# A change to a kernel

A Trainium2 kernel in Tile. Each change is traced through the code before it is run; then its result is given, and at the end why.

## The inputs

From the reference program:

~~~python
D_MODEL = 2048
BATCH = 1
SEQ = 256
DEPTH = 2
GRID_W = 64
CTX_LEN = 256
HD = 64
H_A = 8
D_A = H_A * HD
H_B = 12
HKV_B = 4
D_B = H_B * HD
KV_B = HKV_B * HD
H_C = 6
NOPE_C = 128
ROPE_DIM = 64
QK_C = NOPE_C + ROPE_DIM
V_C = 128
D_C = H_C * V_C
Q_LORA = 768
KV_LORA = 512
D_MIX = D_A + D_B + D_C
N_IN = 3 * D_A + D_B + 2 * KV_B + Q_LORA + KV_LORA + ROPE_DIM + D_MIX
NA_ROWS = 8
NA_COLS = 16
SW_WINDOW = 128
SW_BLOCK = 128
Q_BLOCK = 128
ROPE_BASE = 10000.0
ADA_SCALE = 0.5
EPS = 1e-6
NEG_INF = -1e30
DEPTH_2 = 1
MEM_LEN = 256
SG_CHUNK = 128
SG_GROUPS = 8
SG_WIDTH = D_MODEL // 2
SG_GROUP_DIM = SG_WIDTH // SG_GROUPS
GLA_HEADS = 4
GLA_DK = D_MODEL // 2
GLA_DV = D_MODEL
GLA_HEAD_K = GLA_DK // GLA_HEADS
GLA_HEAD_V = GLA_DV // GLA_HEADS
GLA_GATE_RANK = 16
GLA_TAU = 16.0
GLA_CHUNK = 64
GLA_LOG_DECAY_MIN = -1.0
XA_HEADS = 4
XA_HEAD_DIM = 128
XA_WIDTH = XA_HEADS * XA_HEAD_DIM
D_FF = 5632
CONV_WIDTH = 3
_drawn_inputs = setup_inputs
def setup_inputs(seed=0):
    out = dict(first_inputs(seed))
    for name, value in second_inputs(seed + 1).items():
        if name != "x":
            out[name + "_2"] = value
    return out
def setup_inputs(seed=0):
    import zlib
    import numpy as np
    out = dict(_drawn_inputs(seed))
    spreads = {}
    factors = {'norm_w': 8.0,
     'b_ada': 8.0,
     'qn_a': 8.0,
     'kn_a': 8.0,
     'rpb_a': 8.0,
     'qn_b': 8.0,
     'kn_b': 8.0,
     'sink_b': 8.0,
     'qa_norm': 8.0,
     'kva_norm': 8.0,
     'w_qb': 2.855,
     'qn_c': 8.0,
     'kn_c': 8.0,
     'sg_ln_b_2': 64.0,
     'ffn_conv_b_2': 31.608,
     'pre_norm_mix_2': 7.51,
     'sg_ln_g_2': 8.0,
     'sg_b_2': 8.0,
     'gla_w_gate2_2': 8.0,
     'gla_b_gate_2': 24.45,
     'gla_norm_g_2': 8.0,
     'post_norm_mix_2': 8.0,
     'pre_norm_xa_2': 8.0,
     'mem_norm_g_2': 8.0,
     'post_norm_xa_2': 8.0,
     'pre_norm_ffn_2': 8.0,
     'post_norm_ffn_2': 8.0}
    for name, (base, spread) in spreads.items():
        noise = np.random.default_rng([zlib.crc32(name.encode()), seed]).standard_normal(out[name].shape)
        drawn = base * np.exp(spread * noise) if base else spread * noise
        out[name] = __import__('jax').numpy.asarray(drawn.astype(out[name].dtype))
    for name, factor in factors.items():
        out[name] = (out[name] * factor).astype(out[name].dtype)
    return out
~~~

## The kernel

This version passes the check below. Parts that the changes do not touch are left out, as marked.

~~~python
import math
from contextlib import ExitStack
import numpy as np
import concourse.bass as bass
import concourse.tile as tile
from concourse import mybir
from concourse._compat import with_exitstack
from concourse.masks import make_identity
F32 = mybir.dt.float32
F32R = mybir.dt.float32r
AF = mybir.ActivationFunctionType
OP = mybir.AluOpType
# ... lines 13 to 16 left out
D = 2048
NKT = D // 128
# ... lines 19 to 44 left out
def _cs(name, n):
    CS[name] = (sum(v[1] for v in CS.values()), n)
# ... lines 47 to 49 left out
NCS = sum(v[1] for v in CS.values())
def constants():
    out = np.zeros((128, NCS), np.float32)
    p = np.arange(128)
    def put(name, v):
        a, n = CS[name]
        out[:, a:a + n] = v
    put("flip", (p[:, None] // 64 == p[None] // 64) & (p[:, None] % 64 == 63 - p[None] % 64))
    qc, kc = 63 - p % 64, np.arange(64)
    st = np.clip(qc - 8, 0, 48)
    put("amask", np.where((kc[None] >= st[:, None]) & (kc[None] < st[:, None] + 16), 0.0, NEG))
    put("bm0", np.where(p[None] <= p[:, None], 0.0, NEG))
    put("bm1", np.where(p[None] >= p[:, None], 0.0, NEG))
# ... lines 63 to 66 left out
    ang = np.concatenate([ar, ar, ac, ac], -1).astype(np.float32)
    sgn = np.repeat(np.float32([-1, 1, -1, 1]), 16)
    put("cos", np.cos(ang).astype(np.float32).reshape(2, 128, 64).transpose(1, 0, 2).reshape(128, 128))
    put("sin", (np.sin(ang).astype(np.float32) * sgn).reshape(2, 128, 64).transpose(1, 0, 2).reshape(128, 128))
    same = p[:, None] // 64 == p[None] // 64
    put("tri", same & (p[:, None] <= p[None]))
    put("stri", same & (p[:, None] > p[None]))
    return out
_Z = [[(4160 + 512 * j, 512)] for j in range(4)]
_N512 = lambda n, first=0: [[(first + 512 * j, 512)] for j in range(n)]
CHUNKS = {
# ... lines 78 to 85 stand in the diff
    "xa_wq_2": (D, _N512(1)), "xa_wk_2": (D, _N512(1)), "xa_wv_2": (D, _N512(1)), "xa_wo_2": (512, _N512(4)),
    "ffn_w_up_2": (D, [[(256 * b, 256), (DFF + 256 * b, 256)] for b in range(22)]),
    "ffn_w_down_2": (DFF, _N512(4)),
}
for _l in range(2):
    CHUNKS[f"w_qb{_l}"] = (768, [[(384 * j, 384)] for j in range(3)])
    CHUNKS[f"w_kvb{_l}"] = (512, _N512(3))
    CHUNKS[f"w_out{_l}"] = (D, _N512(4))
PARTS = [(0, 2), (2, 2), (4, 4), (8, 4), (12, 4)]
def packed(name, w):
    rows, chunks = CHUNKS[name]
    out = []
    for ch in chunks:
        x = np.concatenate([w[:, c:c + n] for c, n in ch], axis=1)
        out.append(x.reshape(rows // 256, 2, 128, -1).transpose(0, 2, 1, 3).ravel())
    return np.concatenate(out)
def packed_ada(w):
    x = w[0].reshape(16, 128, 3, D)
    out = [x[:, :, :2, 128 * k0:128 * (k0 + n)].ravel() for k0, n in PARTS]
    for l, n in [(0, n) for n in range(8, 12)] + [(1, n) for n in range(12)]:
        out.append(w[l][:, 512 * n:512 * n + 512].ravel())
    return np.concatenate(out)
class Weights:
    def __init__(self, ap, name):
        self.ap, self.at, o = ap, {}, 0
        rows, chunks = CHUNKS[name]
        for ch in chunks:
            self.at[tuple(ch)] = o
            o += rows * sum(n for _, n in ch)
    def block(self, k0, pieces):
        n = sum(m for _, m in pieces)
        return n, bass.AP(tensor=self.ap.tensor, offset=self.ap.offset + self.at[tuple(pieces)] + k0 * 128 * n,
# ... lines 118 to 120 left out
        self.T, self.n, self.make, self.per, self.units = T, n, make, 512 // T, []
# ... lines 122 to 139 left out
class K:
    rate = urate = 1.0
    lag, lag2 = (wait,), ()
    def __init__(self, ctx, tc, a):
# ... lines 144 to 148 left out
        self.const = ctx.enter_context(tc.tile_pool(name="const", bufs=1))
        self.str = ctx.enter_context(tc.tile_pool(name="stream", bufs=3))
        self.up = ctx.enter_context(tc.tile_pool(name="units", bufs=1))
        self.sm = ctx.enter_context(tc.tile_pool(name="small", bufs=8))
        self.ps = ctx.enter_context(tc.tile_pool(name="psum", bufs=1, space=bass.MemoryType.PSUM))
# ... lines 154 to 158 left out
        self.ident = self.const.tile([128, 128], F32, name="ident")
# ... lines 160 to 164 left out
    def v(self, name, i=0, n=1):
        a = VT[name][0] + i
        return self.vt[:, a:a + n]
# ... lines 168 to 173 left out
    def U(self, name, dt=F32):
        return self.up.tile([128, 512], dt, name=self.name(name), tag="U", bufs=UNITS)
# ... lines 176 to 179 left out
    def psum(self, tag, name="p"):
        return self.ps.tile([128, 512], F32, name=self.name(f"{name}{tag}"), tag=tag,
                            bufs={"d": 4, "s": 2, "t": 1, "o": 1}[tag])
    def small(self, n=16):
        return self.sm.tile([128, 16], F32, name=self.name("sm"), tag="s", bufs=40)[:, :n]
    def push(self, *stages):
        self.jobs.append((self.asked, list(stages)))
    def urge(self, first, then=()):
        new = [*first, *([wait] * HOLD if then else []), *then]
        self.urgent += new
        self.asked += len(new)
# ... lines 191 to 221 left out
    def rstd(self, ss, n, count):
        nc = self.nc
        ms, r = self.small(n), self.small(n)
# ... lines 225 to 227 left out
    def copy(self, out, in_, scale=None):
        nc = self.nc
        self.alt = (self.alt + 1) % 3
        if self.alt:
            if scale is None:
                nc.scalar.activation(out, in_, AF.Copy)
            elif isinstance(scale, float):
                nc.scalar.activation(out, in_, AF.Copy, scale=scale)
            else:
                nc.scalar.activation(out, in_, AF.Identity, scale=scale)
        elif scale is None:
            nc.vector.tensor_copy(out, in_)
        else:
            nc.vector.tensor_scalar(out, in_, scale, None, op0=OP.mult)
    def split(self, hi, lo, src):
        self.nc.scalar.activation(hi, src, AF.Copy)
        self.nc.vector.tensor_sub(lo, src, hi.bitcast(F32))
    def halves(self, src, new=None):
        hi, lo = (new or self.U)("hi", dt=F32R), (new or self.U)("lo", dt=F32R)
        n = src.shape[-1]
        self.split(hi[:, :n], lo[:, :n], src)
        return hi, lo
    def w(self, name):
        return Weights(self.a[name], name)
    def weights(self, w, k0, pieces):
        nc = self.nc
        raw = self.str.tile([128, 2, 512], F32, name=self.name("raw"), tag="raw", bufs=3)
        n, src = w.block(k0, pieces)
        nc.sync.dma_start(raw[:, :, :n], src)
        out = []
        for j in range(2):
            hi = self.str.tile([128, 512], F32R, name=self.name("hi"), tag="hi", bufs=4)
            lo = self.str.tile([128, 512], F32R, name=self.name("lo"), tag="lo", bufs=4)
# ... lines 261 to 267 stand in the diff
        for i in range(0, len(kts), 2):
            ks = kts[i:i + 2]
            wt = self.weights(w, ks[0], pieces)
            for (hi, lo), kt in zip(wt, ks):
# ... lines 272 to 283 stand in the diff
        nt = sum(p[1] for p in pieces) // 128
        banks = [self.psum("d", what) for _ in range(-(-nt // per))]
        for k0 in range(0, nk, 2):
            for j, (hi, lo) in enumerate(self.weights(w, k0, pieces)):
                kt = k0 + j
                xh, xl = act.part(kt, 0), act.part(kt, 1)
                for c in range(nt):
                    s = slice(c * 128, c * 128 + 128)
                    p = banks[c // per][:, c % per * T:c % per * T + T]
                    nc.tensor.matmul(p, lhsT=hi[:, s], rhs=xh, start=kt == 0 and c % per == 0, stop=False,
                                     skip_group_check=True)
                    nc.tensor.matmul(p, lhsT=hi[:, s], rhs=xl, start=False, stop=False, skip_group_check=True)
                    nc.tensor.matmul(p, lhsT=lo[:, s], rhs=xh, start=False, stop=kt == nk - 1, skip_group_check=True)
                self.tick()
        evac(banks)
    def sumsq(self, tiles):
        nc = self.nc
        ss, out = self.small(len(tiles)), self.small(1)
        for i, t in enumerate(tiles):
            scr = self.temp("scr")
            nc.scalar.activation(scr[:, :t.shape[-1]], t, AF.Square, accum_out=ss[:, i:i + 1])
# ... lines 305 to 308 left out
    def unit(self, T, ks, src, gain=None, rb=None, shift=None, new=None):
        nc = self.nc
        n = len(ks) * T
        pt = self.psum("s", "tr")
        for j, kt in enumerate(ks):
            for t in range(T // 128):
                o = j * T + t * 128
                nc.tensor.transpose(pt[:, o:o + 128], src(kt, t), self.ident)
# ... lines 317 to 330 left out
    def rows(self, r, out):
        nc = self.nc
        n = 128 * len(r)
        pt = self.psum("t", "rb")
# ... lines 335 to 339 left out
    def normT(self, X, gain, shift=None, ss=None, now=False):
        T = 128 * len(X)
# ... lines 342 to 354 left out
    def scores(self, qk, nk, bias=None, mask=None, sink=None):
# ... lines 356 to 370 left out
        P = self.temp("P", tag="P", bufs=3)
# ... lines 372 to 378 left out
    def turn(self, P, nk, PT, q):
        pt = self.psum("t", "pT")
# ... lines 381 to 387 left out
    def values(self, parts, nk):
        nc = self.nc
        po = self.psum("o", "o")
# ... lines 391 to 397 left out
class Block1(K):
# ... lines 399 to 408 left out
    def finish_ada(self, l, k0, n):
        nc = self.nc
        t = self.adaT[l]
        for s in range(2):
            sh, sc = t[:, 0, s, k0:k0 + n], t[:, 1, s, k0:k0 + n]
# ... lines 414 to 416 left out
    def ada_pe(self, k0, n, cst, done):
# ... lines 418 to 420 left out
        st = {}
# ... lines 422 to 438 left out
        def end():
            sb = self.temp("ada")
            nc.scalar.activation(sb[:, :W], st[0][:, :W], AF.Copy)
            pt = self.psum("t", "ada")
# ... lines 443 to 452 left out
    def ada_steps(self, l, n, streams):
        nc = self.nc
        w = self.a["w_ada"]
        st = {}
# ... lines 457 to 472 left out
        def end():
            pt = self.psum("t", "ad")
# ... lines 475 to 478 left out
            k0, ns = n % 4 * 4, len(streams)
# ... lines 480 to 487 left out
    def gate(self, l, s, n):
        nc = self.nc
        t = self.adaT[l]
        pt = self.psum("t", "gate")
# ... lines 492 to 498 left out
    def rope_tables(self, l):
# ... lines 500 to 507 left out
        for i, n in enumerate(("qb", "kb", "qc", "kc")):
# ... lines 509 to 515 left out
            for t in range(2):
                for h in range(2):
                    nc.gpsimd.tensor_tensor(So[:, t, :, h], sv[:, t, :, h], gv[:, :, 1 - h], op=OP.mult)
# ... lines 519 to 524 left out
        nc.vector.tensor_scalar(self.nsink, self.sink, -1.0, None, op0=OP.mult)
    def rope(self, out, x, which, t):
        nc = self.nc
        C, S = self.rt[which]
        H = x.shape[1]
        tmp = self.temp("rt")[:, :H * 64]
        hs = x.ap[1][0]
        sw = bass.AP(tensor=x.tensor, offset=x.offset + 16, ap=[list(x.ap[0]), [hs, H], [32, 2], [-16, 2], [1, 16]])
        nc.vector.tensor_tensor(tmp.rearrange("p (n b h d) -> p n b h d", n=H, b=2, h=2), sw,
                                S[:, t].rearrange("p (b h d) -> p b h d", b=2, h=2)[:, None].to_broadcast(
                                    [128, H, 2, 2, 16]), op=OP.mult)
        nc.vector.tensor_tensor(out, x, C[:, None, t].to_broadcast([128, H, 64]), op=OP.mult)
        nc.gpsimd.tensor_tensor(out, out, tmp.rearrange("p (n d) -> p n d", n=H), op=OP.add)
    def head_rstd(self, x, dim, extra=None):
        nc = self.nc
        H, d = x.shape[1], x.shape[2]
        sv = self.temp("sq")[:, :H * d].rearrange("p (n d) -> p n d", n=H)
        nc.scalar.activation(sv, x, AF.Square)
        ss = self.small(H)
        nc.vector.tensor_reduce(ss, sv, op=OP.add, axis=AX.X)
        if extra is not None:
            nc.vector.tensor_scalar(ss, ss, extra, None, op0=OP.add)
# ... lines 547 to 552 stand in the diff
        per = 512 // W
        def go(i0):
            u = self.U("T")
            pt = self.psum("s", "toT")
            for i in range(i0, min(i0 + per, len(rows))):
                b = (i - i0) * W
                for t in cols:
                    nc.tensor.transpose(pt[:, b + t * 128:b + t * 128 + 128], rows[i](t), self.ident)
                for s in range(2):
                    if 2 * s in cols:
                        a = slice(b + s * 256, b + s * 256 + 256)
                        self.copy(u[:, a], pt[:, a], scales[i](s))
                put(i, u[:, b:b + W])
        return [lambda i0=i0: go(i0) for i0 in range(0, len(rows), per)]
    def layer(self, l, h, hl, hcols, qcols, x_get, x_put):
        nc, a = self.nc, self.a
        both = hcols == qcols
        w_in = self.w(f"w_in{l}")
        KTS = list(range(NKT))
# ... lines 572 to 587 stand in the diff
            self.copy(V["va", t], ps)
        def vb_part(t, ps):
            if ("vb", t // 2) not in V:
                V["vb", t // 2] = self.U("vb")
            self.copy(V["vb", t // 2][:, t % 2 * 256:t % 2 * 256 + 256], ps)
        def cq_part(o):
            def f(t, ps):
                x = self.B("cqx", bufs=4, cols=256) if o == 0 else self.N("cq")
                self.copy(x[:, :ps.shape[-1]], ps)
                N.setdefault(("cq", t), []).append(x[:, :ps.shape[-1]])
            return f
        def ckv_part(o):
            def f(t, ps):
                n = min(512 - o, ps.shape[-1])
                if ("ckv", t) not in N:
                    N["ckv", t] = [self.N("ckv")]
                self.copy(N["ckv", t][0][:, o:o + n], ps[:, :n])
                if n < ps.shape[-1]:
                    N["kpe", t] = self.B("kpe", bufs=4, cols=64)
                    self.copy(N["kpe", t], ps[:, n:])
            return f
        def multi(*fs):
            def f(t, ps):
                o = 0
                for n, g in fs:
# ... lines 613 to 665 stand in the diff
            n = sum(x.shape[-1] for x in N[seg, cols[0]])
            def norm(t):
                xs = N.pop((seg, t))
                r = self.rstd(self.sumsq(xs), 1, n)
                for x in xs:
                    nc.vector.tensor_scalar(x, x, r, None, op0=OP.mult)
                src[t] = [x[:, k:k + 128] for x in xs for k in range(0, x.shape[-1], 128)]
            self.urge([lambda t=t: norm(t) for t in cols])
            Tl = 128 * len(cols)
            pl = 512 // Tl
            lora[seg] = Act(Tl, n // 128, lambda u: self.unit(
                Tl, [u * pl + i for i in range(pl)], lambda kt, t: src[cols[t]][kt],
                lambda kt, s: self.v(f"{gname}{l}", kt)))
        def proc_kpe():
            def go(t):
                x = N.pop(("kpe", t))
                kss[t] = self.B("kss", bufs=4, cols=1)
                nc.scalar.activation(self.temp("sq")[:, :64], x, AF.Square, accum_out=kss[t])
                kpr[t] = self.B("kpr", bufs=4, cols=64)
                if t < 2:
                    self.rope(kpr[t][:, None, :], x[:, None, :], "kc", t)
                else:
                    nc.vector.tensor_tensor(kpr[t], x, self.kcg, op=OP.mult)
            self.urge([lambda t=t: go(t) for t in hcols])
        def keys(s):
            return (0, 512, (0, 1, 2, 3)) if s == 0 else (256, 256, (2, 3))
        def job_ab(g, m, s):
            k0, nk, kts = keys(s)
            PTs, P = {}, {}
            def first(hd, q):
# ... lines 696 to 702 stand in the diff
                        rp = a["rp"]
                        for r in range(2):
                            base = ((l * 8 + hd) * 15 + 7 - (2 * t + r)) * 128
                            nc.gpsimd.dma_start(Hv[64 * r:64 * r + 64], bass.AP(
                                tensor=rp.tensor, offset=rp.offset + base, ap=[[1, 64], [128, 4], [1, 64]]))
                        nc.gpsimd.tensor_tensor(Hv, Hv, self.c("amask")[:, None, :].to_broadcast([128, 4, 64]),
# ... lines 709 to 721 stand in the diff
                self.turn(P.pop((hd, q)), nk, PTs[hd], q)
            def val(hd, kt):
                if g == "a":
                    return V["va", kt][:, hd * 64:hd * 64 + 64]
                o = kt % 2 * 256 + hd // 3 * 64
                return V["vb", kt // 2][:, o:o + 64]
            def end():
                po = self.values([(64 * i, PTs[2 * m + i], [val(2 * m + i, kt) for kt in kts]) for i in range(2)], nk)
                ct = m if g == "a" else 4 + m
                self.copy(Y(ct)[:, 256 * s:256 * s + 256], po)
                ready.add((ct, s))
            for hd in (2 * m, 2 * m + 1):
                for q in range(2):
                    st = [lambda hd=hd, q=q: first(hd, q), *self.lag, lambda hd=hd, q=q: second(hd, q)]
                    self.push(*st, *([*self.lag2, end] if hd % 2 and q else []))
        def job_c(hd, s):
            k0, nk, kts = keys(s)
            j, po = hd // 2, hd % 2 * 64
            st, P = {}, {}
            def first(q):
                tt = slice((2 * s + q) * 128, (2 * s + q) * 128 + 128)
                ks = slice(k0, k0 + nk)
                P[q] = self.scores([(Q["c", hd][:, tt], KK["c", hd][:, ks]),
                                    (Q["cr", j][po:po + 64, tt], KK["cr", j][po:po + 64, ks])], nk)
            def second(q):
                if q == 0:
                    st[0] = self.PT(nk)
                self.turn(P.pop(q), nk, st[0], q)
            def end():
                vs = [V[kt // 2, j][:, kt % 2 * 256 + hd % 2 * 128:kt % 2 * 256 + hd % 2 * 128 + 128] for kt in kts]
                p = self.values([(0, st[0], vs)], nk)
                ct = 10 + hd
                o = ct % per * T + 256 * s
                nc.vector.tensor_mul(Y(ct)[:, 256 * s:256 * s + 256], p, Zu[ct // per][:, o:o + 256])
                ready.add((ct, s))
            self.push(lambda: first(0), *self.lag, lambda: second(0))
            self.push(lambda: first(1), *self.lag, lambda: second(1), *self.lag2, end)
        def z_chunk(ct0):
            def evac(banks):
                for i, p in enumerate(banks):
                    u = ct0 // per + i
                    if u * per >= 10:
                        Zu[u] = self.U("Z")
                        nc.scalar.activation(Zu[u], p, AF.Silu)
                        continue
                    assert all((u * per + k, s) in ready for k in range(per) for s in streams)
                    x = self.temp("sz")
# ... lines 769 to 796 stand in the diff
            lora_norm("cq", qcols, "qa_norm")
            dn([(3584, 288)], hcols, ckv_part(0), "ckv")
            dn([(3872, 288)], hcols, ckv_part(288), "ckv")
            lora_norm("ckv", hcols, "kva_norm")
            proc_kpe()
            z_chunk(12)
# ... lines 803 to 825 stand in the diff
            z_chunk(8)
        qsc = 192.0 ** -0.5
        wq, wk = self.w(f"w_qb{l}"), self.w(f"w_kvb{l}")
        def c_put(kind, j):
            def put(i, x):
                (Q if kind == "q" else KK)[("c", 2 * j + i) if i < 2 else ("cr", j)] = x
            return put
        def c_q(j):
            self.dense(lora["cq"], list(range(6)), wq, [(384 * j, 384)], qcols, to_nat("qc"), what=f"L{l}qc")
            src = {}
            xs = {t: N.pop(("qc", t)) for t in qcols}
            def norm(t):
                x = src[t] = xs[t]
                xv = x[:, :384].rearrange("p (n d) -> p n d", n=2)
                r = self.head_rstd(xv, 192)
                o = x[:, 384:512].rearrange("p (n d) -> p n d", n=2)
                y = self.temp("rq")[:, :128].rearrange("p (n d) -> p n d", n=2) if t < 2 else o
                for b, e, z in ((0, 128, xv[:, :, 0:128]), (128, 192, y)):
                    nc.vector.tensor_tensor(z, xv[:, :, b:e], r[:, :, None].to_broadcast([128, 2, e - b]), op=OP.mult)
                if t < 2:
                    self.rope(o, y, "qc", t)
            gn, gr = self.gains[l, "qcn"], self.gains[l, "qcr"]
            self.urge([lambda t=t: norm(t) for t in qcols],
                      self.toT([lambda t: src[t][:, 0:128], lambda t: src[t][:, 192:320], lambda t: src[t][:, 384:512]],
                               qcols, [lambda s: gn, lambda s: gn, lambda s: gr if s else qsc], c_put("q", j)))
        def c_k(j):
            def evac(t, ps):
                x = N["kc", t] = self.N("kc")
                pv = ps.rearrange("p (n d) -> p n d", n=2)
                self.copy(x[:, :256].rearrange("p (n d) -> p n d", n=2), pv[:, :, 0:128])
                if (t // 2, j) not in V:
                    V[t // 2, j] = self.U("vc")
                self.copy(V[t // 2, j][:, t % 2 * 256:t % 2 * 256 + 256].rearrange("p (n d) -> p n d", n=2),
                          pv[:, :, 128:256])
            self.dense(lora["ckv"], list(range(4)), wk, [(512 * j, 512)], hcols, evac, what=f"L{l}kc")
            src = {}
            xs = {t: N.pop(("kc", t)) for t in hcols}
            def norm(t):
                x = src[t] = xs[t]
                xv = x[:, :256].rearrange("p (n d) -> p n d", n=2)
                r = self.head_rstd(xv, 192, extra=kss[t])
                nc.vector.tensor_tensor(xv, xv, r[:, :, None].to_broadcast([128, 2, 128]), op=OP.mult)
                for i in range(2):
                    nc.vector.tensor_scalar(x[:, 256 + 64 * i:320 + 64 * i], kpr[t], r[:, i:i + 1], None, op0=OP.mult)
# ... lines 870 to 889 left out
        for j in range(4):
            def evac(t, ps):
                s = t // 2
                tmp = self.temp("ot")
                nc.vector.tensor_tensor(tmp, ps, G_[s, j], op=OP.mult)
                src = x_get(t, j)
                xo[t, j] = x_put(t, j)
                (nc.vector if j == 3 else nc.gpsimd).tensor_tensor(xo[t, j], src, tmp, op=OP.add)
                if j == 0:
                    ss[t] = self.small(4)
                nc.scalar.activation(self.temp("sq"), xo[t, j], AF.Square, accum_out=ss[t][:, j:j + 1])
                if both and s == 0:
                    nc.gpsimd.dma_start(self.spill[t * 128:t * 128 + 128, j * 512:j * 512 + 512], xo[t, j])
# ... lines 903 to 912 left out
    def first_products(self, h, w, chunks):
        h.limit = 0
        def steps(i):
            k0, n = PARTS[i]
# ... lines 917 to 923 left out
        for i, (k0, n) in enumerate(PARTS):
# ... lines 925 to 928 left out
            for pieces, put, dst in chunks:
                evac = put if i == 0 else lambda t, ps: self.nc.vector.tensor_add(dst(t), dst(t), ps)
# ... lines 931 to 933 left out
    def block1(self):
        nc, a, tc = self.nc, self.a, self.tc
        with ExitStack() as es:
            self.bp = es.enter_context(tc.tile_pool(name="blk1", bufs=1))
            X = []
# ... lines 939 to 960 left out
            self.spill = es.enter_context(tc.tile_pool(name="spill", bufs=1, space=bass.MemoryType.DRAM)).tile(
                [256, D], F32, name="x1d")
            def xget(l):
                def f(t, j):
                    u = self.B("xo", tag="raw2", bufs=3)
                    src = (a["x" if t < 2 else "ctx"][0], self.spill)[l]
                    nc.gpsimd.dma_start(u, src[t % 2 * 128:t % 2 * 128 + 128, j * 512:j * 512 + 512])
                    return u
# ... lines 969 to 974 left out
            hl = self.normT(X[:2], *mod(1, 0), ss=ss[:2])
# ... lines 976 to 984 left out
class Block2(Block1):
# ... lines 986 to 995 left out
    def post(self, X, off, out=None):
# ... lines 997 to 1000 left out
        def evac(j):
            def f(t, ps):
                nc.scalar.activation(self.temp("sq"), ps, AF.Square, accum_out=ss[t][:, j:j + 1])
                y[t, j] = self.U("y")
                nc.vector.tensor_mul(y[t, j], ps, g[j])
            return f
# ... lines 1007 to 1027 left out
    def mixer(self, X, ss):
# ... lines 1029 to 1031 left out
        KTS = list(range(NKT))
# ... lines 1033 to 1049 left out
            def f(t, ps):
                if (t, j) not in vs:
                    vs[t, j] = self.U("vs")
                nc.scalar.activation(vs[t, j][:, o:o + ps.shape[-1]], ps, AF.Gelu)
# ... lines 1054 to 1058 left out
        def rank():
            for t in T2:
                pt = self.psum("t", "glr")
# ... lines 1062 to 1078 left out
        self.dense(h, KTS, w, [(8192, 16), (1536, 248)], T2, e_first, what="glr")
# ... lines 1080 to 1084 left out
        self.dense(h, KTS, w, [(1784, 264)], T2, vs_part(1, 248), what="vs")
        ec, en, eb = {}, {}, {}
        dec = self.B("dec", bufs=1, cols=32).rearrange("p (d c) -> p d c", d=8)
        def exps(ch):
# ... lines 1089 to 1091 left out
            pt = self.psum("s", "ex")
# ... lines 1093 to 1100 left out
        for _ in range(14):
            self.push(wait)
        for ch in range(8):
            self.push(lambda ch=ch: exps(ch))
        self.dense(h, KTS, w, [(1024, 512)], T2, vs_part(0, 0), what="vs")
# ... lines 1106 to 1120 left out
        def sg_mix(u):
            pt = self.psum("s", "sg")
# ... lines 1123 to 1136 left out
        V = {}
        def e_v(j):
            def f(t, ps):
                V[t, j] = self.U("v")
                self.copy(V[t, j], ps)
# ... lines 1142 to 1158 left out
        def gla(hd):
            qa, ka, kb = ec[hd], en[hd], eb[hd]
            at = self.B("gat")
            st = {}
            def inner():
# ... lines 1164 to 1178 left out
                for d in range(2):
                    o = d * 256
                    nc.scalar.activation(kb[:, o:o + 64], kb[:, o:o + 64], AF.Identity, scale=dec[:, 2 * hd + d, 1:2])
                    nc.scalar.activation(qa[:, o + 192:o + 256], qa[:, o + 192:o + 256], AF.Identity,
                                         scale=dec[:, 2 * hd + d, 2:3])
# ... lines 1184 to 1190 left out
            def values(half):
                po = self.psum("o", "glv")
# ... lines 1193 to 1202 left out
            def norm():
                pn = self.psum("t", "gln")
                for t in T2:
                    for i in range(4):
                        o = i % 2 * 256 + t * 128
                        nc.tensor.matmul(pn[:, t:t + 1], lhsT=st["sq", i // 2][:, o:o + 128], rhs=self.ones[:, 0:1],
                                         start=i == 0, stop=i == 3, skip_group_check=True)
                r = self.rstd(pn[:, 0:2], 2, 512)
                st["r"] = r
            def scale():
# ... lines 1213 to 1217 left out
        for hd in range(4):
# ... lines 1219 to 1245 left out
                def f(banks):
                    for b, p in enumerate(banks):
                        sg[i, b] = self.B("sig", bufs=4)
                        nc.scalar.activation(sg[i, b], p, AF.Sigmoid)
                return f
            def e_p(i):
                def f(banks):
                    for b, p in enumerate(banks):
                        nc.vector.tensor_mul(sg[i, b], p, sg[i, b])
                        if i:
                            x = sg[0, b]
                            nc.vector.tensor_add(x, x, sg[1, b])
                            new = None if n == 0 else lambda name, dt: self.B(name, tag="mT", bufs=12, dt=dt)
                            mT.append(self.halves(x, new))
# ... lines 1260 to 1274 left out
    def memory(self):
        X = []
# ... lines 1277 to 1281 left out
    def cross(self, X, ss, M):
        nc, a = self.nc, self.a
        T2 = [0, 1]
        KTS = list(range(NKT))
        Kt, Q, V, o = [], [], {}, {}
# ... lines 1287 to 1301 left out
        def job(hd, q):
            P = {}
            b = hd % 2 * 256
            def first():
# ... lines 1306 to 1311 left out
        for hd in range(4):
# ... lines 1313 to 1329 left out
    def ffn(self, X, ss, out):
# ... lines 1331 to 1333 left out
        for b in range(22):
            def evac(banks):
                c = {}
                for g, p in enumerate(banks):
                    c[g] = self.B("cv", bufs=4)
                    for i in range(2):
                        ct = g * 44 + 2 * b + i
                        s, d = p[:, i * 256:i * 256 + 256], c[g][:, i * 256:i * 256 + 256]
                        nc.scalar.activation(d, s, AF.Identity, scale=self.v("cw2", ct), bias=self.v("cb", ct))
                        nc.vector.scalar_tensor_tensor(d[:, 1:], s[:, :255], self.v("cw1", ct), d[:, 1:],
                                                       op0=OP.mult, op1=OP.add)
                        nc.vector.scalar_tensor_tensor(d[:, 2:], s[:, :254], self.v("cw0", ct), d[:, 2:],
                                                       op0=OP.mult, op1=OP.add)
                nc.scalar.activation(c[0], c[0], AF.Gelu_apprx_tanh)
                nc.vector.tensor_mul(c[0], c[0], c[1])
                new = (lambda name, dt: self.B(name, tag="act", bufs=16, dt=dt)) if b < 8 else None
                units.append(self.halves(c[0], new))
# ... lines 1351 to 1406 left out
def kernel(**inputs):
# ... lines 1408 to 1416 left out
    outs = [nc.dram_tensor(f"out_{i}_dram", s, _mybir.dt.from_np(np.dtype(d)), kind="ExternalOutput").ap()
# ... lines 1418 to 1422 left out
~~~

## The check

Each version is built for the chip and then run in the instruction-level simulator with its race detector on. The run must end, and the outputs must be finite and agree with the reference within bounds. A version can fail by a data race, a semaphore race, a deadlock, NaN or inf, wrong values, a read of memory that it has not written, or a refusal by the build. The simulator fills memory that was never written with NaN and refuses most reads of bytes that still belong to an earlier tile. Tile gives a tile its slot at its first write; tiles of one tag take their slots in the order in which the code first writes them, while other ready work may be reordered; a deadlock over slots is found when the kernel is built.

## Change 1, to the kernel above

~~~diff
--- before.py
+++ after.py
@@ -78,8 +78,8 @@
     "w_in0": (D, [[(1024, 512)], [(0, 256), (512, 256)], [(256, 256), (768, 256)], [(2560, 512)],
                   [(1536, 384), (2304, 128)], [(1920, 384), (2432, 128)], [(3072, 512)], [(3584, 288)],
                   [(3872, 288)]] + _Z),
-    "w_in1": (D, [[(0, 512)], [(512, 512)], [(1024, 512)], [(2304, 512)], [(3584, 288)], [(3872, 288)],
-                  [(1536, 384)], [(1920, 384)], [(2816, 256)], [(3072, 512)]] + _Z),
+    "w_in1": (D, [[(2816, 256)], [(1024, 512)], [(0, 256), (512, 256)], [(256, 256), (768, 256)], [(2304, 512)],
+                  [(3584, 288)], [(3872, 288)], [(1536, 384)], [(1920, 384)], [(3072, 512)]] + _Z),
     "w_in_2": (D, [[(8192, 16), (1536, 248)], [(1784, 264)], [(1024, 512)]] + _N512(2) + _N512(12, 2048)
                + _N512(8, 8208)),
     "w_proj_a_2": (1024, _N512(4)), "w_proj_b_2": (D, _N512(4)), "w_out_2": (D, _N512(4)),
@@ -261,7 +261,7 @@
             self.split(hi[:, :n], lo[:, :n], raw[:, j, :n])
             out.append((hi, lo))
         return out
-    def dense(self, act, kts, w, pieces, cols, evac, what="d"):
+    def dense(self, act, kts, w, pieces, cols, evac, what="d", skip={}):
         nc = self.nc
         n = sum(p[1] for p in pieces)
         ps = {t: self.psum("d", what) for t in cols}
@@ -272,12 +272,13 @@
                 first, last = kt == kts[0], kt == kts[-1]
                 for t in cols:
                     xh, xl = act.tok(kt, t)
-                    nc.tensor.matmul(ps[t][:, :n], lhsT=xh, rhs=hi[:, :n], start=first, stop=False)
-                    nc.tensor.matmul(ps[t][:, :n], lhsT=xh, rhs=lo[:, :n], start=False, stop=False)
-                    nc.tensor.matmul(ps[t][:, :n], lhsT=xl, rhs=hi[:, :n], start=False, stop=last)
+                    a = slice(skip.get(t, 0), n)
+                    nc.tensor.matmul(ps[t][:, a], lhsT=xh, rhs=hi[:, a], start=first, stop=False)
+                    nc.tensor.matmul(ps[t][:, a], lhsT=xh, rhs=lo[:, a], start=False, stop=False)
+                    nc.tensor.matmul(ps[t][:, a], lhsT=xl, rhs=hi[:, a], start=False, stop=last)
                 self.tick()
         for t in cols:
-            evac(t, ps[t][:, :n])
+            evac(t, ps[t][:, skip.get(t, 0):n], *([skip[t]] if t in skip else []))
     def denseT(self, act, w, pieces, evac, what="e"):
         nc = self.nc
         T, per, nk = act.T, act.per, act.n
@@ -547,6 +548,30 @@
         return self.rstd(ss, H, dim)
     def N(self, name):
         return self.B(name, tag="N", bufs=8)
+    def stacked(self, src, cols, scales, outs, pars, low=None):
+        nc = self.nc
+        pt = self.psum("s", "st")
+        for i, t in enumerate(cols):
+            nc.tensor.transpose(pt[:, i * 128:i * 128 + 128], src(t), self.ident)
+        n = 128 * len(cols)
+        parts = [(slice(0, n), scales[0])] if len(scales) == 1 else [(slice(0, 256), scales[0]),
+                                                                     (slice(256, n), scales[1])]
+        half = lambda x: slice(64 * x, 64 * x + 64)
+        for i, (out, par) in enumerate(zip(outs, pars)):
+            dst = out[half(1 - par)] if low is None else low[half(i)]
+            for a, sc in parts:
+                x = pt[half(i), a]
+                for h in [par] if low is None else [0, 1]:
+                    if sc is None or isinstance(sc, float):
+                        nc.scalar.activation(out[half(h), a], x, AF.Copy, scale=1.0 if sc is None else sc)
+                    else:
+                        nc.scalar.activation(out[half(h), a], x, AF.Identity, scale=sc[half(i)])
+                hi = out[half(par), a].bitcast(F32)
+                if sc is None:
+                    nc.vector.tensor_sub(dst[:, a], x, hi)
+                else:
+                    nc.vector.scalar_tensor_tensor(dst[:, a], x, sc if isinstance(sc, float) else sc[half(par)], hi,
+                                                   op0=OP.mult, op1=OP.subtract)
     def toT(self, rows, cols, scales, put):
         nc = self.nc
         W = 512 if max(cols) > 1 else 256
@@ -572,16 +597,16 @@
         T = 128 * len(qcols)
         per = 512 // T
         streams = [0, 1] if both else [0]
-        N, V, Q, KK, Yu, Zu = {}, {}, {}, {}, {}, {}
+        N, V, Q, KK, KL, Yu, Zu = {}, {}, {}, {}, {}, {}, {}
         ready = set()
         def Y(ct):
             if ct // per not in Yu:
                 Yu[ct // per] = self.U("Y")
             return Yu[ct // per][:, ct % per * T:ct % per * T + T]
         def to_nat(key):
-            def f(t, ps):
-                N[key, t] = self.N(key)
-                self.copy(N[key, t][:, :ps.shape[-1]], ps)
+            def f(t, ps, o=0):
+                x = N[key, t] = self.N(key)
+                self.copy(x[:, o:o + ps.shape[-1]], ps)
             return f
         def to_va(t, ps):
             V["va", t] = self.U("va")
@@ -613,53 +638,51 @@
                     g(t, ps[:, o:o + n])
                     o += n
             return f
-        def b_evac(key, nq, nk):
-            def f(t, ps):
-                x = N[key, t] = self.N(key)
-                self.copy(x[:, :nq * 64].rearrange("p (g c d) -> p g c d", g=3, c=2),
-                          ps[:, :nq * 64].rearrange("p (c g d) -> p g c d", g=3, c=2))
-                if nk:
-                    self.copy(x[:, nq * 64:(nq + nk) * 64], ps[:, nq * 64:])
-            return f
         def normed(x, n):
             xv = x[:, :n * 64].rearrange("p (n d) -> p n d", n=n)
             r = self.head_rstd(xv, 64)
             nc.vector.tensor_tensor(xv, xv, r[:, :, None].to_broadcast([128, n, 64]), op=OP.mult)
             return xv
-        def place(g, kinds):
-            def put(i, x):
-                (Q if kinds[i][0] == "q" else KK)[g, kinds[i][1]] = x
-            return put
         def pairs(src, n):
             return [lambda t, i=i: src[t][:, i * 128:i * 128 + 128] for i in range(n)]
-        def proc_a(key, cols, kinds):
-            src = {}
-            def norm(t):
-                src[t] = N.pop((key, t))
-                normed(src[t], 2 * len(kinds))
-            g = {"q": self.gains[l, "qa"], "k": self.gains[l, "ka"]}
-            self.urge([lambda t=t: norm(t) for t in cols],
-                      self.toT(pairs(src, len(kinds)), cols, [lambda s, k=k: g[k] for k, _ in kinds],
-                               place("a", kinds)))
-        def proc_b(key, cols, kinds):
-            src = {}
-            nq = sum(k == "q" for k, _ in kinds)
-            nk = len(kinds)
-            def norm(t):
-                x = N.pop((key, t))
-                xv = normed(x, 2 * nk)
-                if t < 2:
-                    o = self.N("ro")
-                    ov = o.rearrange("p (n d) -> p n d", n=8)
-                    if nq:
-                        self.rope(ov[:, :2 * nq], xv[:, :2 * nq], "qb", t)
-                    if nq < nk:
-                        self.rope(ov[:, 2 * nq:2 * nk], xv[:, 2 * nq:], "kb", t)
-                    x = o
-                src[t] = x
-            sc = {"q": lambda s: self.gains[l, "qb"] if s else 0.125, "k": lambda s: self.v(f"kn_b{l}") if s else None}
-            self.urge([lambda t=t: norm(t) for t in cols],
-                      self.toT(pairs(src, nk), cols, [sc[k] for k, _ in kinds], place("b", kinds)))
+        def pair(key, i):
+            return lambda t: N[key, t][:, i * 64:i * 64 + 128]
+        def q_stack(g, key, m, i, cols, scales):
+            def go():
+                for hd in (2 * m, 2 * m + 1):
+                    if T == 512 or hd % 2 == 0:
+                        u = self.U("q", dt=F32R)
+                    Q[g, hd] = u[:, 512 - T:] if hd % 2 else u[:, :T]
+                self.stacked(pair(key, i), cols, scales, [Q[g, 2 * m], Q[g, 2 * m + 1]],
+                             [(h // 3 if g == "b" else h) % 2 for h in (2 * m, 2 * m + 1)])
+            return go
+        def k_stack(g, key, m, i, scales):
+            def go():
+                KL[g, m] = self.U("kl", dt=F32R)
+                for k in range(2):
+                    KK[g, 2 * m + k] = self.U("k", dt=F32R)
+                self.stacked(pair(key, i), hcols, scales, [KK[g, 2 * m], KK[g, 2 * m + 1]], [0, 1], KL[g, m])
+            return go
+        def norm_b(key, t, nq, nk):
+            x = N[key, t]
+            xv = normed(x, nq + nk)
+            if t < 2:
+                o = N[key, t] = self.N("ro")
+                ov = o.rearrange("p (n d) -> p n d", n=8)
+                if nq:
+                    self.rope(ov[:, :nq], xv[:, :nq], "qb", t)
+                if nk:
+                    self.rope(ov[:, nq:nq + nk], xv[:, nq:], "kb", t)
+        gq, gk = self.gains[l, "qb"], self.v(f"kn_b{l}")
+        q_sc, k_sc = ([0.125, gq] if both else [0.125]), [None, gk]
+        def stages(fs):
+            for f in fs:
+                self.push(f)
+        def attend(job, makes, ms):
+            for i, m in enumerate(ms):
+                if i + 1 < len(ms):
+                    stages(makes[i + 1])
+                queue(job, [m])
         lora, kpr, kss = {}, {}, {}
         def lora_norm(seg, cols, gname):
             src = {}
@@ -696,7 +719,6 @@
                 t = 2 * s + q
                 kw = {}
                 if g == "a":
-                    qi, po, ki = hd // 2, hd % 2 * 64, hd // 2
                     if s == 0:
                         H = self.B("H", bufs=2, cols=256)
                         Hv = H.rearrange("p (a b) -> p a b", a=4)
@@ -709,13 +731,13 @@
                                                 op=OP.add)
                         kw["bias"] = H
                 else:
-                    kv = hd // 3
-                    qi, po, ki = kv // 2 * 3 + hd % 3, kv % 2 * 64, kv // 2
                     kw["sink"] = (self.sink[:, hd:hd + 1], self.nsink[:, hd:hd + 1])
                     if s == 0:
                         kw["mask"] = (128, self.c("bm0")) if t == 0 else (0, self.c("bm1"))
-                P[hd, q] = self.scores([(Q[g, qi][po:po + 64, t * 128:t * 128 + 128],
-                                         KK[g, ki][po:po + 64, k0:k0 + nk])], nk, **kw)
+                kv = hd // 3 if g == "b" else hd
+                r = slice(kv % 2 * 64, kv % 2 * 64 + 64)
+                x, ks = Q[g, hd][:, t * 128:t * 128 + 128], slice(k0, k0 + nk)
+                P[hd, q] = self.scores([(x, KK[g, kv][:, ks]), (x[r], KL[g, kv // 2][r, ks])], nk, **kw)
             def second(hd, q):
                 if q == 0:
                     PTs[hd] = self.PT(nk)
@@ -769,28 +791,39 @@
                     nc.scalar.activation(x, p, AF.Silu)
                     nc.vector.tensor_mul(Yu[u], Yu[u], x)
             self.denseT(hl, w_in, [(4160 + 128 * ct0, 512)], evac, what=f"L{l}z")
-        def dn(pieces, cols, evac, what):
-            self.dense(h if cols == hcols else hl, KTS, w_in, pieces, cols, evac, what=f"L{l}{what}")
+        def dn(pieces, cols, evac, what, skip={}):
+            self.dense(h if cols == hcols else hl, KTS, w_in, pieces, cols, evac, what=f"L{l}{what}", skip=skip)
         def queue(job, ms):
             for m in ms:
                 for s in streams:
                     job(m, s)
         ja, jb = (lambda m, s: job_ab("a", m, s)), (lambda m, s: job_ab("b", m, s))
+        A = lambda i: [(256 * i, 256), (512 + 256 * i, 256)]
+        a_sc = [self.gains[l, "qa"]], [self.gains[l, "ka"]]
+        def group_a():
+            makes = []
+            for m in range(4):
+                q = q_stack("a", f"a{m // 2}", m, m % 2 * 2, qcols, a_sc[0])
+                makes.append([q, k_stack("a", f"a{m // 2}", m, 4 + m % 2 * 2, a_sc[1])])
+            def norm(i, t):
+                x = N[f"a{i}", t]
+                normed(x if t in qcols else x[:, 256:], 8 if t in qcols else 4)
+            self.urge([lambda t=t: norm(0, t) for t in hcols], makes[0])
+            self.urge([lambda t=t: norm(1, t) for t in hcols])
+            attend(ja, makes, range(4))
         if both:
-            A = lambda i: [(256 * i, 256), (512 + 256 * i, 256)]
-            kinds = lambda i: [("q", 2 * i), ("q", 2 * i + 1), ("k", 2 * i), ("k", 2 * i + 1)]
             self.first_products(h, w_in, [([(1024, 512)], to_va, lambda t: V["va", t]),
                                           (A(0), to_nat("a0"), lambda t: N["a0", t]),
                                           (A(1), to_nat("a1"), lambda t: N["a1", t])])
             self.rope_tables(l)
-            for i in range(2):
-                proc_a(f"a{i}", hcols, kinds(i))
-            queue(ja, range(4))
+            group_a()
             dn([(2560, 512)], hcols, multi((256, vb_part), (256, cq_part(0))), "vb")
             for i in range(2):
-                dn([(1536 + 384 * i, 384), (2304 + 128 * i, 128)], hcols, b_evac(f"b{i}", 6, 2), "b")
-                proc_b(f"b{i}", hcols, [("q", 3 * i), ("q", 3 * i + 1), ("q", 3 * i + 2), ("k", i)])
-                queue(jb, range(3 * i, 3 * i + 3))
+                dn([(1536 + 384 * i, 384), (2304 + 128 * i, 128)], hcols, to_nat(f"b{i}"), "b")
+                makes = [[q_stack("b", f"b{i}", 3 * i + k, 2 * k, hcols, q_sc)] for k in range(3)]
+                self.urge([lambda t=t, i=i: norm_b(f"b{i}", t, 6, 2) for t in hcols],
+                          [k_stack("b", f"b{i}", i, 6, k_sc)] + makes[0])
+                attend(jb, makes, range(3 * i, 3 * i + 3))
                 if i == 0:
                     z_chunk(0)
             dn([(3072, 512)], hcols, cq_part(256), "cq")
@@ -803,23 +836,23 @@
             z_chunk(4)
             z_chunk(8)
         else:
-            dn([(0, 512)], qcols, to_nat("qa"), "qa")
-            proc_a("qa", qcols, [("q", i) for i in range(4)])
-            dn([(512, 512)], hcols, to_nat("ka"), "ka")
-            proc_a("ka", hcols, [("k", i) for i in range(4)])
+            dn([(2816, 256)], qcols, cq_part(0), "cq")
             dn([(1024, 512)], hcols, to_va, "va")
+            for i in range(2):
+                dn(A(i), hcols, to_nat(f"a{i}"), "a", {2: 256, 3: 256})
+            group_a()
             dn([(2304, 512)], hcols, multi((256, to_nat("kb")), (256, vb_part)), "kb")
-            proc_b("kb", hcols, [("k", 0), ("k", 1)])
+            self.urge([lambda t=t: norm_b("kb", t, 0, 4) for t in hcols])
             dn([(3584, 288)], hcols, ckv_part(0), "ckv")
             dn([(3872, 288)], hcols, ckv_part(288), "ckv")
             lora_norm("ckv", hcols, "kva_norm")
             proc_kpe()
-            queue(ja, range(4))
+            self.urge([k_stack("b", "kb", i, 2 * i, k_sc) for i in range(2)])
             for i in range(2):
-                dn([(1536 + 384 * i, 384)], qcols, b_evac(f"qb{i}", 6, 0), "qb")
-                proc_b(f"qb{i}", qcols, [("q", 3 * i + k) for k in range(3)])
-                queue(jb, range(3 * i, 3 * i + 3))
-            dn([(2816, 256)], qcols, cq_part(0), "cq")
+                dn([(1536 + 384 * i, 384)], qcols, to_nat(f"qb{i}"), "qb")
+                makes = [[q_stack("b", f"qb{i}", 3 * i + k, 2 * k, qcols, q_sc)] for k in range(3)]
+                self.urge([lambda t=t, i=i: norm_b(f"qb{i}", t, 6, 0) for t in qcols], makes[0])
+                attend(jb, makes, range(3 * i, 3 * i + 3))
             dn([(3072, 512)], qcols, cq_part(256), "cq")
             lora_norm("cq", qcols, "qa_norm")
             z_chunk(12)
~~~

### Trace

1. Hunks in order.
- `CHUNKS["w_in1"]`: the DRAM packing of layer 1 gets a new order, with two two-piece chunks in place of `(0,512)` and `(512,512)`.
- `dense`: new `skip`; a token's matmul columns become `slice(skip.get(t,0), n)` in its "d" bank, and a third argument goes to `evac`.
- `stacked`: new; one "s" bank, ACT and DVE writes to F32R "U" tiles.
- `to_nat`: optional column offset into an "N" tile.
- `b_evac`, `place`, `proc_a`, `proc_b` go; `pair`, `q_stack`, `k_stack`, `norm_b`, `attend` come; "N" entries are no longer popped for these heads.
- `job_ab`: scores take two products.
- The layer body: stacks are made per head pair, and layer 1 is reordered.

2. Are the weight keys found? Layer 1 asks for `[(2816,256)]`, `[(1024,512)]`, `A(0)=[(0,256),(512,256)]`, `A(1)=[(256,256),(768,256)]`, `[(2304,512)]`, two of 288, two of 384 and `[(3072,512)]`. All are in the new list. Offsets come from `self.at[tuple(pieces)]`, so only membership counts. Layer 0 uses its unchanged entries.

3. The skipped columns. For t=2 in layer 1, `a` is 256:512, so the first matmul with `start` writes only those columns of its bank. `evac(t, ps[t][:, 256:512], 256)` makes `to_nat` write `x[:, 256:512]`. Columns 0:256 of that "N" tile stay unwritten. `norm` takes `x[:, 256:]` with 4 heads there, and `k_stack` reads from `i=4` or 6, columns 256:384 or 384:512. `q_stack` runs only over `qcols`, 0 and 1. No unwritten byte is read.

4. Does `q` from `h` equal `q` from `hl`? The old keys for tokens 0 and 1 already came from `h`, and `dn` chooses by `cols == hcols`. The construction of `h` is left out; the printed lines use both as the same normed input.

5. Head order. Layer 0 `b0`: six q heads in columns 0:384, kv 0 and 1 in 384:512. `q_stack("b","b0",3i+k,2k)` takes heads 6i+2k and the next. First: heads 0,1, `kv=hd//3` gives 0,0. Middle: heads 2,3 give 0,1. Last, i=1, k=2: heads 10,11 give 3,3, parity 1,1. `k_stack(..., i, 6)` fills KK 2i, 2i+1. The old regrouping in `b_evac` is no longer needed since no q must share the partition half of its key.

6. `stacked` arithmetic, heads 0,1 of b, `pars=[0,0]`. For i=1, x is partitions 64:128 of the bank; ACT writes hi to `out[0:64]`, DVE writes x·sc − hi to `out[64:128]`. Keys: ACT writes hi to both halves, DVE writes lo into `low[half(i)]`. Product one is (qhi+qlo)·khi over 128 rows; product two, rows `r=half(kv%2)`, is qhi·klo. `r` is the half holding qhi because `par` is the same parity. Only qlo·klo is dropped.

7. Legal operands? DVE reads x from PSUM and hi from SBUF, one PSUM input, and the scalar `sc[half(par)]` sits in the same quadrant as hi. The hang that the Trainium skill describes for VectorE needs two SBUF tensor inputs in different quadrants; here the other input is in PSUM. Output from another half than x follows the start addresses. Gains must repeat per 64 rows; the old code scaled two heads of 64 in one [128] column, which demands the same.

8. Scales. Layer 0 q: `[0.125, gq]` over 0:256 and 256:512, matching the old s=0 and s=1. Layer 1 q: one scale over 256. k: `None` writes with Copy and `tensor_sub`. `gq` is now evaluated in layer 1 too, which the old lambda never did for s=1; the filling of `gains` is left out, but "qcn" is already read eagerly in both layers.

9. Q storage. T=512: each head gets its own U, `u[:, 0:]`. T=256: even allocates, odd takes `u[:, 256:]` of the same tile. `t*128` stays within 256 in layer 1.

10. Slots of "N", 8. Layer 0 fills all with a0 and a1. The next writer is `b0`, after the `vb` dense, which writes no "N". a0 ends with `makes[1]`, pushed before any a job; a1 ends with `makes[3]`. Could `ro` of b0 wait for a1 while b0's `k_stack` takes its "s" bank ahead of `makes[3]`? Stages before `makes[3]` complete: 2+26+2+26+2=58, with 13 stages per job and two streams. Ticks of vb and b0: 32. `z_chunk(0)` asserts that all a jobs, 104 stages, are ready within 48 ticks in the old order; unless a drain lies in hidden lines, the pace exceeds two per tick. At that pace about 70 stages pass by b0's evacuation, so `makes[3]` precedes. The pacing lines are left out, so this closes with a small margin.

11. Layer 1 "N": a0, a1 eight; kb 4; ro 2; ckv 4. `k_stack` of kb is urged only after both ckv denses, 48 ticks from `group_a`; `makes[3]` needs 2+13+2+13+2=32 stages. Then kb t2,t3, two `ro` and four ckv make 8, and the urged stacks free four before the next `qb0` tiles at its dense's end. `qb0` x and `ro` are four; its x free after rope for `qb1`. No cycle appears.

12. "U" slots. Layer 0 a: 5 tiles per pair, two pairs staged, 10 against the old 8. b: 3 keys plus two pairs of q, 7 against 8. Layer 1 kb: 6 against 2, while its q is 1 per pair. `UNITS` is left out; `attend` makes one pair ahead, which bounds growth.

13. Do stages find their names? `attend` pushes `makes[i+1]` before job i, and `makes[0]` is urged after the norms; `job_ab` reads `Q`, `KK`, `KL` only afterwards. `cqx` has bufs=4 and holds 2 tiles across layer 1.

14. No printed line yields wrong bytes or an illegal operand. The riskiest accesses are the `ro` writes into "N" slots of a1, closed by the order `makes[3]` before b's stacks, as far as pacing shows; a slot deadlock is the likeliest way to fail. The forecast is a pass.

Verdict before the run: it passes the check (chance of passing: 70 in 100).

### Result

The version passed the check.

## Why change 1 passed

A near version deadlocked:

~~~text
DeadlockException: Deadlock detected!
Tile xo_4224_17960 (needed by I-17961, InstDMACopy from kernel.py::1000) is waiting for a slot of tag 'raw2' of pool 'blk1' (bufs=3); all of that tag's slots are held by xo_4166_17749, xo_4171_17758, xo_4220_17952.
Tile qb0_3297_14069 (needed by I-14070, InstActivation from kernel.py::233) is waiting for a slot of tag 'N' of pool 'blk1' (bufs=8); all of that tag's slots are held by ckv_3110_13312, ckv_3111_13314, ckv_3112_13316, ckv_3113_13318, kb_2976_12730, kb_2978_12734, ro_2992_12772, ro_2998_12798.
[cut]
~~~

From that version to this one:

~~~diff
--- before.py
+++ after.py
@@ -653,5 +653,5 @@
                     if T == 512 or hd % 2 == 0:
                         u = self.U("q", dt=F32R)
-                    Q[g, hd] = u[:, :T] if hd % 2 == 0 else u[:, 512 - T:]
+                    Q[g, hd] = u[:, 512 - T:] if hd % 2 else u[:, :T]
                 self.stacked(pair(key, i), cols, scales, [Q[g, 2 * m], Q[g, 2 * m + 1]],
                              [(h // 3 if g == "b" else h) % 2 for h in (2 * m, 2 * m + 1)])
@@ -848,9 +848,9 @@
             lora_norm("ckv", hcols, "kva_norm")
             proc_kpe()
-            ks = [k_stack("b", "kb", i, 2 * i, k_sc) for i in range(2)]
+            self.urge([k_stack("b", "kb", i, 2 * i, k_sc) for i in range(2)])
             for i in range(2):
                 dn([(1536 + 384 * i, 384)], qcols, to_nat(f"qb{i}"), "qb")
                 makes = [[q_stack("b", f"qb{i}", 3 * i + k, 2 * k, qcols, q_sc)] for k in range(3)]
-                self.urge([lambda t=t, i=i: norm_b(f"qb{i}", t, 6, 0) for t in qcols], [ks[i]] + makes[0])
+                self.urge([lambda t=t, i=i: norm_b(f"qb{i}", t, 6, 0) for t in qcols], makes[0])
                 attend(jb, makes, range(3 * i, 3 * i + 3))
             dn([(3072, 512)], qcols, cq_part(256), "cq")
~~~

The near version stops at tag `N` of `blk1`, `bufs=8`, in layer 1 when `qb0` is evacuated. Live then are four `ckv` tiles, `kb` for tokens 2 and 3, and two `ro` tiles: the eight holders that the message lists. `kb` and `ro` are read by both key stacks (columns 0:128 and 128:256), so their slots return only after the second stack.

`self.urge([k_stack("b", "kb", i, 2 * i, k_sc) for i in range(2)])` queues both stacks before the `qb0` product. They free four slots, enough for two `qb0` tiles and the two `ro` tiles of its `norm_b`. The pacing code is left out; the pass shows that the stacks come in time.

The near version kept the stacks in `ks` and urged `[ks[i]] + makes[0]` after `dn(... qb{i} ...)`. The first write of `qb0` (I-14070, an activation from `copy`) then needed a slot whose last reader, `ks[1]`, came only after the `qb1` product. The stacks' own scalar writes also stood later in the code. The `ckv` readers evidently come later too, though that code is left out. The `raw2` wait is likely a consequence. The rule comes from the code's order and the message: a slot must be releasable by readers that do not themselves wait, through data or through the slot order of a tag, for the write that needs it.

On a chip. No chip run of this version is shown, and a pass in the simulator leaves that open.

The trace in hindsight. The forecast was right. Step 11 decided it: its count, "kb t2,t3, two ro and four ckv make 8", equals the message's holders, and the early urge closes it. It did not check the earlier requests: `kb` asks for four slots after 16 ticks, `ckv` after 32; the pass settles those.

Step 12 is false in "7 against 8": 7 is the count for one `i`, where the old code made 4 tiles; 8 was the old total over both. Step 5 gives a wrong reason: by `x[r]` and `KL[g, kv // 2][r, ks]` the high part of q must still lie in the half of its key's low part; the regrouping can go because `stacked` puts it there by `pars`, whichever half of the bank it comes from.

Step 14 put the greatest risk on `ro` over `a1`; the near run shows it at `qb0`. Steps 4, 8, 10, 11 and 12 rest partly on left-out lines (normed inputs, gains, pacing, `UNITS`); the result settles those doubts for this build.

To carry over. When a change keeps normalised tiles in a bounded tag for later stages, list the holders at the next first write of that tag, and check that each needed slot's last reader is queued before that write.
